# A change to a kernel

A Trainium2 kernel in raw Bass for eight cores. Each change is traced through the code before it is run; then its result is given, and at the end why.

## The inputs

From the reference program:

~~~python
D_MODEL = 1024
BATCH = 16
SEQ = 2048
DEPTH = 2
GRID_W = 64
CTX_LEN = 256
N_EVEN = (DEPTH + 1) // 2
N_ODD = DEPTH // 2
A_WIDTH = D_MODEL // 2
DIFF_HEADS = 4
DIFF_DH = 64
DIFF_VDIM = 2 * DIFF_DH
DIFF_QK = DIFF_HEADS * 2 * DIFF_DH
B_WIDTH = DIFF_HEADS * DIFF_VDIM
EVEN_IN = 3 * A_WIDTH + 2 * DIFF_QK + B_WIDTH
EVEN_MIX = A_WIDTH + B_WIDTH
C_WIDTH = D_MODEL // 2
C_GROUPS = 4
C_GROUP_DIM = C_WIDTH // C_GROUPS
NA_HEADS = 8
NA_DH = 64
D_WIDTH = NA_HEADS * NA_DH
ODD_IN = C_WIDTH + 3 * D_WIDTH
ODD_MIX = C_WIDTH + D_WIDTH
NA_KR_MAX = 8
NA_KC = 16
D_FF = 2816
N_EXPERTS = 8
TOP_K = 2
D_FF_EXPERT = 3584
ROPE_THETA = 10000.0
LN_EPS = 1e-5
RMS_EPS = 1e-5
Q_BLOCK = 128
NEG_INF = -1e30
DEEPNORM_ALPHA = (2 * DEPTH) ** 0.25
DEEPNORM_BETA = (8 * DEPTH) ** -0.25
kernel_name = 'hybrid_diffusion_conv_diffattn_fnet_natten_moe'
def setup_inputs(seed: int = 0) -> dict:
    key = jax.random.key(seed)
    ks = jax.random.split(key, 32)
    d = D_MODEL
    beta = DEEPNORM_BETA
    def nrm(k, shape, scale):
        return jax.random.normal(k, shape, jnp.float32) * scale
    return {
        'x': nrm(ks[0], (BATCH, SEQ, d), 1.0),
        'c': nrm(ks[1], (BATCH, d), 1.0),
        'ctx': nrm(ks[2], (BATCH, CTX_LEN, d), 1.0),
        'c_ctx': nrm(ks[3], (d,), 1.0),
        'w_mod': nrm(ks[4], (DEPTH, d, 6 * d), d ** -0.5),
        'b_mod': nrm(ks[5], (DEPTH, 6 * d), 0.02),
        'ln_g': 1.0 + nrm(ks[6], (DEPTH, 2, d), 0.02),
        'ln_b': nrm(ks[7], (DEPTH, 2, d), 0.02),
        'e_w_in': nrm(ks[8], (N_EVEN, d, EVEN_IN), d ** -0.5),
        'e_conv': nrm(ks[9], (N_EVEN, 3, A_WIDTH), 3 ** -0.5),
        'e_lam_q1': nrm(ks[10], (N_EVEN, DIFF_DH), 0.1),
        'e_lam_k1': nrm(ks[11], (N_EVEN, DIFF_DH), 0.1),
        'e_lam_q2': nrm(ks[12], (N_EVEN, DIFF_DH), 0.1),
        'e_lam_k2': nrm(ks[13], (N_EVEN, DIFF_DH), 0.1),
        'e_subln_g': 1.0 + nrm(ks[14], (N_EVEN, DIFF_VDIM), 0.02),
        'e_w_o': nrm(ks[15], (N_EVEN, EVEN_MIX, d), beta * EVEN_MIX ** -0.5),
        'e_ffn_gate': nrm(ks[16], (N_EVEN, d, D_FF), d ** -0.5),
        'e_ffn_up': nrm(ks[17], (N_EVEN, d, D_FF), d ** -0.5),
        'e_ffn_down': nrm(ks[18], (N_EVEN, D_FF, d), beta * D_FF ** -0.5),
        'o_w_in': nrm(ks[19], (N_ODD, d, ODD_IN), d ** -0.5),
        'o_rpb': nrm(ks[20], (N_ODD, NA_HEADS, 2 * NA_KR_MAX - 1, 2 * NA_KC - 1), 0.1),
        'o_w_o': nrm(ks[21], (N_ODD, ODD_MIX, d), beta * ODD_MIX ** -0.5),
        'o_router': nrm(ks[22], (N_ODD, d, N_EXPERTS), d ** -0.5),
        'o_exp_gate': nrm(ks[23], (N_ODD, N_EXPERTS, d, D_FF_EXPERT), d ** -0.5),
        'o_exp_up': nrm(ks[24], (N_ODD, N_EXPERTS, d, D_FF_EXPERT), d ** -0.5),
        'o_exp_down': nrm(ks[25], (N_ODD, N_EXPERTS, D_FF_EXPERT, d), beta * D_FF_EXPERT ** -0.5),
    }
~~~

## The kernel

This version passes the check below. Parts that the changes do not touch are left out, as marked.

~~~python
import contextlib
import itertools
import math
import numpy as np
import ml_dtypes
import concourse.bass as bass
import concourse.mybir as mybir
from concourse.ap import AP
from concourse.bass_utils import run_bass_kernel_spmd
F32 = mybir.dt.float32
BF16 = mybir.dt.bfloat16
I32 = mybir.dt.int32
# ... lines 13 to 17 left out
D = 1024
L = 2048
LC = 256
TT = L + LC
NT = TT // 128
DEPTH = 2
ALPHA = (2 * DEPTH) ** 0.25
LN_EPS = 1e-5
# ... lines 26 to 28 left out
N_EXP = 8
D_FFE = 3584
GRID_W = 64
CHE = D_FFE // 128
NGRP = CHE // 4
TM = 512
MAXROW = 4096 + TM
class Sched:
# ... lines 37 to 39 left out
        self.ops = []
        self._stack = []
    def op(self, eng, fn, reads=(), writes=(), tile=None, alts=None):
        self.ops.append(dict(eng=eng, fn=fn, reads=tuple(reads), writes=tuple(writes),
                             dma=False, semkey=None, barrier=False, tile=tile, alts=alts))
    def dma(self, queue, fn, reads=(), writes=(), semkey=None, free=False, tile=None, pace=None):
        assert semkey is not None
        self.ops.append(dict(eng=queue, fn=fn, reads=tuple(reads), writes=tuple(writes),
                             dma=True, semkey=semkey, barrier=False, free=free, tile=tile, alts=(fn, fn), pace=pace))
    def capture(self):
        self._stack.append(self.ops)
        self.ops = []
    def end_capture(self):
        c = self.ops
        self.ops = self._stack.pop()
        return c
    def extend_interleaved(self, lists):
        n = max(len(l) for l in lists)
        for i in range(n):
            for l in lists:
                if i < len(l):
                    self.ops.append(l[i])
    def barrier(self, fn):
        self.ops.append(dict(eng="dve", fn=fn, reads=(), writes=(), dma=False, semkey=None,
                             barrier=True))
    def run(self):
        nc = self.nc
        ops = self.ops
# ... lines 68 to 147 left out
                key = ("dma", o["semkey"])
# ... lines 149 to 154 left out
        before = {}
# ... lines 156 to 166 left out
        waited = {e: {} for e in self.ENGS}
# ... lines 168 to 176 left out
                if key[0] == "dma" and issued.get(key, 0) > val and not (o["dma"] and ("dma", o["semkey"]) == key):
                    print("SCHED WARNING: partial DMA-sem wait", key, val, issued[key], "op", i, o["eng"])
            if o["dma"]:
                issued[("dma", o["semkey"])] = sig[i][1]
# ... lines 181 to 187 left out
        with contextlib.ExitStack() as st:
# ... lines 189 to 194 left out
            def make(engname):
                def emit(eng, items, mode):
                    for (i, wl) in items:
                        for key, val in wl:
                            eng.wait_ge(sems[key], val)
                        o = ops[i]
                        fn = o["fn"] if mode == 3 else (o["alts"][mode - 1] if mode else None)
                        s = sig[i]
                        if fn is None and s is None:
                            continue
                        inst = fn(eng) if fn is not None else eng.nop()
                        if s is not None:
                            assert inst is not None, "op %d returned no instruction" % i
                            inst.then_inc(sems[s[0]], s[2])
                def bulk(eng, items, tile):
                    pre = dict(before[tile])
                    for _, wl in items:
                        for key, val in wl:
                            if key[0] == "dma" and sigop[(key, val)] < first[tile]:
                                pre[key] = max(val, pre.get(key, 0))
                    for key, val in pre.items():
                        eng.wait_ge(sems[key], val)
                    ns = sum(1 for i, _ in items if sig[i] is not None)
                    if ns:
                        self.tick(engname, eng).then_inc(sems[("eng", engname)], ns)
                    post = {}
                    for _, wl in items:
                        for key, val in wl:
                            post[key] = max(val, post.get(key, 0))
                    for key, val in post.items():
                        if val > pre.get(key, 0) and key != ("eng", engname):
                            eng.wait_ge(sems[key], val)
                def body(eng):
                    for n_, (tile, grp) in enumerate(itertools.groupby(streams[engname], key=lambda x: ops[x[0]].get("tile"))):
                        items = list(grp)
                        if tile is None:
                            emit(eng, items, 3)
# ... lines 232 to 250 stand in the diff
            block.vector(make("dve"))
            block.gpsimd(make("pool"))
            block.sync(make("sp"))
def host_consts():
# ... lines 255 to 258 left out
    row = (t // GRID_W).astype(np.float32)
# ... lines 260 to 297 left out
def flat_ap(t, offset, dims):
    return AP(t, offset, [list(d) for d in dims])
class K:
    def __init__(self, NB=2, stop=None, dumps=()):
        self.NB = NB
        self.R = NB + 1
# ... lines 304 to 307 left out
        self.S = Sched(nc)
        self.T = {}
        T = self.T
        T["x"] = nc.dram_tensor("x", [NB, L, D], F32, kind="ExternalInput")
        T["c"] = nc.dram_tensor("c", [NB, D], F32, kind="ExternalInput")
        T["ctx"] = nc.dram_tensor("ctx", [NB, LC, D], F32, kind="ExternalInput")
# ... lines 314 to 320 left out
        T["hs"] = nc.dram_tensor("hs", [N_EXP * MAXROW * D * 2], U8, kind="Internal")
# ... lines 322 to 334 left out
        T["modv"] = nc.dram_tensor("modv", [2, self.R, 6144], F32, kind="Internal")
        T["xres"] = nc.dram_tensor("xres", [NB, TT, D], F32, kind="Internal")
# ... lines 337 to 344 left out
    def view(self, off, shape, dt):
        esz = 4 if dt == F32 else 2
        nel = int(np.prod(shape))
        nb = nel * esz
        assert off % 4 == 0 and off + nb <= self.ARENA_BYTES, (off, nb, self.ARENA_BYTES)
        a = self.arena[:, off // 2: (off + nb) // 2]
        if dt == F32:
            a = a.bitcast(F32)
        if len(shape) == 2:
            a = a.rearrange("p (a b) -> p a b", a=shape[0])
        elif len(shape) == 3:
            a = a.rearrange("p (a b c) -> p a b c", a=shape[0], b=shape[1])
        return a
# ... lines 358 to 365 left out
    def phase_barrier(self):
        bt = self.bar_tile
        self.S.barrier(lambda e: e.memset(bt[:, 0:1], 0.0))
    def build(self):
        nc = self.nc
        S = self.S
        self.final_reads = []
        with contextlib.ExitStack() as st:
            self.hfm = st.enter_context(nc.sbuf_tensor("hfm", [128, 8, TT], BF16))
# ... lines 375 to 381 left out
            NG = self.NB * 4
# ... lines 383 to 393 left out
            self.rslot = st.enter_context(nc.sbuf_tensor("rslot", [128, NG, 8], U32))
            self.rp = st.enter_context(nc.sbuf_tensor("rp", [128, NG, 2, 4], F32))
            self.mtf = st.enter_context(nc.sbuf_tensor("mtf", [128, 8, 32], F32))
            self.mtg = st.enter_context(nc.sbuf_tensor("mtg", [128, 4, 32], F32))
            self.mti = st.enter_context(nc.sbuf_tensor("mti", [128, 16, 32], I32))
            self.rpadu = st.enter_context(nc.sbuf_tensor("rpadu", [128, 4, 8], U32))
            self.zt = st.enter_context(nc.sbuf_tensor("zt", [128, 1024], BF16))
# ... lines 401 to 406 left out
            S.dma("sp", lambda e: e.dma_start(out=self.ident[:], in_=T["ident"].ap()), writes=["ident"], semkey="c_ident")
            S.dma("sp", lambda e: e.dma_start(out=self.ones[:], in_=T["ones"].ap()), writes=["ones"], semkey="c_ones")
            S.dma("sp", lambda e: e.dma_start(out=self.trist[:], in_=T["trist"].ap()), writes=["trist"], semkey="c_trist")
# ... lines 410 to 434 left out
    def mod_list(self, i, ngs, offs, obm, omo, bank):
        S, T, R = self.S, self.T, self.R
        ps = self.psum
        nw = len(offs)
        wm = [self.view(o, (8, 512), F32) for o in offs]
# ... lines 440 to 446 left out
            S.dma("sp", lambda e: e.dma_start(out=wm[k], in_=wsrc), writes=[("wm", k)], semkey=("wm", k))
# ... lines 448 to 450 left out
                  writes=[("bmod", k)], semkey=("bmod", k))
        def group(n):
# ... lines 453 to 467 left out
            S.dma("sp", lambda e: e.dma_start(out=T["modv"].ap()[i][:, ng * 512:(ng + 1) * 512], in_=mo[0:R, :]),
                  reads=[("mo", k2)], writes=[("modv", i, ng)], semkey=("modv", k2))
# ... lines 470 to 481 left out
    def phase_mod(self):
        S, T, R, NB = self.S, self.T, self.R, self.NB
        self.phase_barrier()
        cT = self.view(0, (8, R), F32)
        scT = self.scT
        for r in range(R):
            if r < NB:
                src = flat_ap(T["c"], r * D, [[1, 128], [128, 8], [1, 1]])
            else:
                src = flat_ap(T["c_ctx"], 0, [[1, 128], [128, 8], [1, 1]])
            S.dma("sp", lambda e, src=src, r=r: e.dma_start(out=cT[:, :, r:r + 1], in_=src,
                                                          allow_slow_non_contiguous=True),
# ... lines 494 to 500 stand in the diff
        for n_, nm in enumerate(("e_lam_q1", "e_lam_k1", "e_lam_q2", "e_lam_k2")):
# ... lines 502 to 519 left out
        S.dma("sp", lambda e: e.dma_start(out=sm[:, 10:11], in_=flat_ap(T["e_subln_g"], 0, [[1, 128], [1, 1]])),
# ... lines 521 to 528 stand in the diff
        src = flat_ap(T["modv"], (layer * self.R + row) * 6144 + j * 1024, [[0, 128], [1, 1024]])
        self.S.dma("sp", lambda e: e.dma_start(out=slot_ap, in_=src), reads=[("modv", layer, 2 * j), ("modv", layer, 2 * j + 1)],
                   writes=[key], semkey=key)
    def bc_load_ln(self, slot_ap, key, name, layer, s):
        T = self.T
        src = flat_ap(T[name], (layer * 2 + s) * 1024, [[0, 128], [1, 1024]])
        self.S.dma("sp", lambda e: e.dma_start(out=slot_ap, in_=src), writes=[key], semkey=key)
    def modulate_transpose(self, xt, xkey, sc, sckey, sh, shkey, tmp, tmpkey, hb, hbkey, t, banks, h32=None, h32key=None):
        S = self.S
        ps = self.psum
# ... lines 539 to 547 left out
        for half in range(2):
# ... lines 549 to 563 left out
        S = self.S
# ... lines 565 to 569 left out
        ec = self.epsc(LN_EPS)
# ... lines 571 to 579 left out
    def epsc(self, val):
        if not hasattr(self, "_eps"):
            self._eps = {}
        if val not in self._eps:
            col = 16 + len(self._eps)
            ap = self.small[:, col:col + 1]
            self.S.op("dve", lambda e: e.memset(ap, float(val)), writes=[("epsc", col)])
            self._eps[val] = (ap, ("epsc", col))
        return self._eps[val][0]
# ... lines 589 to 592 left out
A_SCR = 36864
# ... lines 594 to 597 left out
A_WB = 126976
# ... lines 599 to 601 left out
    self.bc = [self.view(A_BC + i * 4096, (1024,), F32) for i in range(6)]
    self.work = [self.view(A_WORK + i * 4096, (1024,), F32) for i in range(6)]
    self.hb = [self.view(A_HB + i * 2048, (1024,), BF16) for i in range(2)]
K.common_views = _k_common_views
def _tile_src(self, b, t):
    T = self.T
# ... lines 608 to 610 left out
K.tile_src = _tile_src
# ... lines 612 to 614 left out
    mv = self.small[:, base + 12:base + 16]
    return st, mv
K.stats_views = _stats_views
def _tm_tile(self, b, layer, t, mode, wr_b=None, wo=None):
    S, T = self.S, self.T
    ps = self.psum
    r = t % 2
    X, Y, W = self.work[r], self.work[2 + r], self.work[4 + r]
    kX, kY, kW = ("wX", r), ("wY", r), ("wW", r)
# ... lines 624 to 626 left out
    bc = self.bc
    if mode == "s1" or (mode == "s3" and layer == 0):
        src, rk = self.tile_src(b, t), []
    else:
        src, rk = T["xres"].ap()[b, t * 128:(t + 1) * 128, :], [("xres", b, t)]
    S.dma("sp", lambda e: e.dma_start(out=X, in_=src), reads=rk, writes=[kX], semkey=kX)
# ... lines 633 to 656 left out
        st_, mv = self.stats_views(r)
# ... lines 658 to 661 left out
        ec = self.epsc(LN_EPS)
# ... lines 663 to 679 left out
                  reads=[kY], writes=[("xres", b, t)], semkey=("xres_st", r))
# ... lines 681 to 686 left out
    for half in range(2):
        bank = min(2 * r + half, 2) if (mode == "s3" and layer == 0) else 2 * r + half
        def tr(e, half=half, bank=bank):
# ... lines 690 to 699 left out
K.tm_tile = _tm_tile
def _tm_phase(self, b, layer, mode, wr_b=None, wo=None):
    S = self.S
    kinds = ("ctx", "lat") if (layer == 0) else ("lat",)
    for kind in kinds:
        row = self.NB if kind == "ctx" else b
        tiles = list(range(0, 2)) if kind == "ctx" else list(range(2, NT))
# ... lines 707 to 718 left out
        for i in range(0, len(tiles), 2):
            lists = []
# ... lines 721 to 728 left out
                self.route_group(b, i // 4)
# ... lines 730 to 746 stand in the diff
    S = self.S
# ... lines 748 to 759 left out
K.load_wst = _load_wst
def _precast(self, n):
    S, T = self.S, self.T
    ngu = N_EXP * NGRP
    nd = N_EXP * 2
    for _ in range(n):
# ... lines 766 to 769 left out
        if i >= nd:
            i -= nd
            S.dma("pool", lambda e, i=i: e.dma_start(out=T["wgub"].ap().bitcast(BF16)[i * 1048576:(i + 1) * 1048576].rearrange("(a b) -> a b", b=2048),
                                                     in_=T["wgu"].ap()[i].rearrange("p (a b) -> (p a) b", b=2048)),
                  writes=[("wgub", i)], semkey="pc", free=True, pace="pe")
# ... lines 775 to 779 left out
K.precast = _precast
def _proj_fm(self, wst, wkeys, t0, size, bank):
    ps = self.psum
# ... lines 783 to 788 left out
K.proj_fm = _proj_fm
def _rsqrt_act(self, out, in_, scale, epsval, rkeys, wkey, tmp, tmpkey):
    S = self.S
    ec = self.epsc(epsval)
# ... lines 793 to 795 left out
K.rsqrt_act = _rsqrt_act
def _merge_lists(self, lists):
    tot = [len(l) for l in lists]
    pos = [0] * len(lists)
# ... lines 800 to 812 left out
K.merge_lists = _merge_lists
# ... lines 814 to 820 left out
    S, T = self.S, self.T
    ps = self.psum
# ... lines 823 to 848 left out
    S.dma("sp", lambda e: e.dma_start(out=ropec, in_=T["ropec"].ap()), writes=["ropec"], semkey="ropec")
    S.dma("sp", lambda e: e.dma_start(out=ropes, in_=T["ropes"].ap()), writes=["ropes"], semkey="ropes")
# ... lines 851 to 891 left out
        l0 = t0 - 256
        co, si = ropec[:, l0:l0 + 512], ropes[:, l0:l0 + 512]
# ... lines 894 to 935 left out
        b1 = c_bank()
# ... lines 937 to 968 left out
K.l0_proj = _l0_proj
NZD = 9
NET = 12
def _l0_attn(self, b):
    S, T = self.S, self.T
    ps = self.psum
# ... lines 975 to 989 left out
    lt = take(2048, (512,), F32)
# ... lines 991 to 1119 left out
    for n in range(NI):
# ... lines 1121 to 1123 left out
        if n in starts:
            si = starts.index(n)
            if si == 17:
# ... lines 1127 to 1132 stand in the diff
            elif si < 18:
                self.precast(1)
        rest(n)
    self.dump("mixattn_b%d" % b, mix[:, 4:8, :], (128, 4, TT), BF16, [("mixa", hd, ti) for hd in range(4) for ti in range(5)])
K.l0_attn = _l0_attn
K.s2_l0 = _s2_l0
# ... lines 1139 to 1141 left out
K.wo_view = _wo_view
def _wo_prefetch(self, b, layer):
    S, T = self.S, self.T
    wo = self.wo_view(layer)
    wname = "e_w_o" if layer == 0 else "o_w_o"
    S.dma("pool", lambda e: e.dma_start(out=wo[:, :, :], in_=T[wname].ap()[0].rearrange("(k p) n -> p k n", p=128)),
          writes=[("wo", b, layer)], semkey="wo", free=True, pace="pe")
K.wo_prefetch = _wo_prefetch
def _s3(self, b, layer):
    S, T = self.S, self.T
    ps = self.psum
    self.phase_barrier()
    self.common_views()
    mix = self.mix
    wo = self.wo_view(layer)
# ... lines 1157 to 1162 stand in the diff
        N = [bc[3], bc[4]]
        idf = self.view(A_HB, (128,), F32)
        fo = A_HB + 512
        fm = [self.view(fo + i * 32, (8,), F32) for i in range(10)]
        fg, fb = fm[0], fm[1]
    else:
        N = [self.view(63488 + i * 4096, (1024,), F32) for i in range(2)]
        W = [self.view(122880 + i * 4096, (1024,), F32) for i in range(2)]
# ... lines 1171 to 1173 left out
        self.hb8 = [self.view(A_SCR + 10240 + i * 2048, (1024,), BF16) for i in range(8)]
    def xload(i):
# ... lines 1176 to 1178 left out
        if layer == 0:
            src, rk = self.tile_src(b, t), []
        else:
            src, rk = T["xres"].ap()[b, t * 128:(t + 1) * 128, :], [("xres", b, t)]
        S.dma("sp", lambda e: e.dma_start(out=X[i % 3], in_=src), reads=rk, writes=[("tX", i % 3)], semkey=("tX", i % 3))
# ... lines 1184 to 1191 left out
    if layer == 0:
        for k_, (nm, off, rk) in enumerate((("ln_g", 0, []), ("ln_b", 0, []),
                                            ("modv", self.NB * 6144 + 4096, [("modv", 0, 8), ("modv", 0, 9)]), ("modv", self.NB * 6144 + 3072, [("modv", 0, 6), ("modv", 0, 7)]),
# ... lines 1195 to 1201 stand in the diff
            S.op("dve", lambda e, sc=sc, Bk=Bk: e.tensor_tensor(out=Bk, in0=fb, in1=sc, op=ALU.mult), reads=[("fm", 1), ("fm", 2 + 2 * kd)], writes=[("fm", 7 + 2 * kd)])
            S.op("dve", lambda e, sh=sh, Bk=Bk: e.tensor_tensor(out=Bk, in0=Bk, in1=sh, op=ALU.add), reads=[("fm", 7 + 2 * kd), ("fm", 3 + 2 * kd)], writes=[("fm", 7 + 2 * kd)])
# ... lines 1204 to 1208 left out
    def mmA(i):
        t = tiles[i]
        for n_ in range(2):
# ... lines 1212 to 1215 left out
                return ins
# ... lines 1217 to 1223 stand in the diff
            S.op("dve", lambda e, n_=n_, bank=bank: e.tensor_tensor(out=y[:, n_ * 512:(n_ + 1) * 512], in0=ps[:, bank, :], in1=g[:, n_ * 512:(n_ + 1) * 512], op=ALU.mult),
                 reads=[("ps", bank), kg], writes=[kY])
        S.op("dve", lambda e: e.scalar_tensor_tensor(out=y, in0=X[i % 3], scalar=ALPHA, in1=y, op0=ALU.mult, op1=ALU.add),
             reads=[("tX", i % 3), kY], writes=[kY])
        st_, mv = self.stats_views(i % 2)
        sk = ("lnstats", i % 2)
        for hf in range(2):
            S.op("dve", lambda e, hf=hf: e.bn_stats(out=st_[:, hf, :], in_=y[:, hf * 512:(hf + 1) * 512]), reads=[kY], writes=[(sk, hf)])
        S.op("dve", lambda e: e.bn_aggr(out=mv[:, 0:2], in_=st_[:, :, :]), reads=[(sk, 0), (sk, 1)], writes=[(sk, "mv")])
    def actA(i):
        st_, mv = self.stats_views(i % 2)
        sk = ("lnstats", i % 2)
        ec = self.epsc(LN_EPS)
        S.op("act", lambda e: e.activation(out=mv[:, 2:3], in_=mv[:, 1:2], func=AF.Ln, bias=ec, scale=1.0),
             reads=[(sk, "mv"), self.eps_key(LN_EPS)], writes=[(sk, "ln")])
        S.op("act", lambda e: e.activation(out=mv[:, 3:4], in_=mv[:, 2:3], func=AF.Exp, scale=-0.5), reads=[(sk, "ln")], writes=[(sk, "rstd")])
# ... lines 1240 to 1246 stand in the diff
        S.op("act", lambda e: e.activation(out=N[i % 2], in_=y, func=AF.Identity, bias=nmr, scale=mv[:, 3:4]),
# ... lines 1248 to 1258 stand in the diff
            S.op("dve", lambda e: e.tensor_tensor(out=w, in0=w, in1=bc[4], op=ALU.add), reads=[kW, ("bc", 4)], writes=[kW])
    def tr(i):
        src, ks = (N[i % 2], ("tN", i % 2)) if layer == 0 else (W[i % 2], ("tW", i % 2))
        for half in range(2):
# ... lines 1263 to 1271 left out
        for half in range(2):
# ... lines 1273 to 1289 left out
    def logits(i):
        lt = tiles[i] - 2
# ... lines 1292 to 1295 left out
        S.op("pe", mm, reads=[("thT", i % 2, 0), ("thT", i % 2, 1), "wr32"], writes=[("ps", 3)])
# ... lines 1297 to 1302 stand in the diff
        if ok(s_ - 1):
# ... lines 1304 to 1324 left out
        if ok(s_):
# ... lines 1326 to 1338 stand in the diff
    if layer == 0:
        self.dump("hfm2_l%d_b%d" % (layer, b), self.hfm[:, :, :], (128, 8, TT), BF16, self.hfm_keys(0, TT))
K.s3 = _s3
def _router_tile(self, h32, hkey, wr_b, lt, junk, junkkey, r):
    S = self.S
    ps = self.psum
# ... lines 1345 to 1349 left out
    for half in range(2):
        bank = 4 + 2 * r + half
        def trl(e, half=half, bank=bank):
# ... lines 1353 to 1362 left out
        n_ = 0
# ... lines 1364 to 1370 left out
K.router_tile = _router_tile
def _bcast_last(ap, n):
    return ap.unsqueeze(2).to_broadcast([ap.shape[0], ap.shape[1], n])
def _moe_init(self):
    S = self.S
    S.op("dve", lambda e: e.memset(self.rmask[:, :, :], 1.0), writes=["rmask"])
    S.op("dve", lambda e: e.memset(self.rmask[:, :, 0:1], 0.0), reads=["rmask"], writes=["rmask"])
    for e_ in range(N_EXP):
        S.op("dve", lambda e, e_=e_: e.memset(self.ebase[:, e_:e_ + 1], float(e_ * MAXROW)), writes=[("ebase", e_)])
    S.op("dve", lambda e: e.tensor_copy(out=self.rpos[:, :], in_=self.ebase[:, :]),
         reads=[("ebase", e_) for e_ in range(N_EXP)], writes=["rpos"])
# ... lines 1382 to 1389 stand in the diff
    S.op("dve", lambda e: e.tensor_scalar(out=pf, in0=self.rpos[:, :], scalar1=ps[:, 4, 0:1], scalar2=None, op0=ALU.add),
         reads=["rpos", ("ps", 4)], writes=["rpad"])
# ... lines 1392 to 1405 stand in the diff
    ps = self.psum
    G = b * 4 + g
# ... lines 1408 to 1437 left out
    tot, inc, pos = self.rtot, self.rinc, self.rpos
# ... lines 1439 to 1449 left out
    S.op("dve", lambda e: e.tensor_tensor(out=inc[:, :, :], in0=oh[:, :, :, :].rearrange("p k t e -> p (k t) e"),
# ... lines 1451 to 1462 stand in the diff
    f, g_, ti = self.mtf, self.mtg, self.mti
# ... lines 1464 to 1480 left out
    ex, rw = g_[:, 1, :], g_[:, 2, :]
# ... lines 1482 to 1501 left out
    def emit(slot, src, srck, mul, add):
# ... lines 1503 to 1512 stand in the diff
    S.op("dve", lambda e: e.tensor_scalar(out=zz, in0=zz, scalar1=self.rpos[:, 7:8], scalar2=None, op0=ALU.mult), reads=["mzz", "rpos"], writes=["mzz"])
# ... lines 1514 to 1519 stand in the diff
# ... lines 1520 to 1528 left out
    for e_ in range(N_EXP):
# ... lines 1530 to 1534 left out
K.moe_table = _moe_table
def _moe(self):
    S, T = self.S, self.T
# ... lines 1538 to 1544 stand in the diff
    hid = self.view(o, (CHE, 512), BF16)
# ... lines 1546 to 1568 left out
    hsk = [("hs", G, k, t) for G in range(self.NB * 4) for k in range(2) for t in range(4)]
    def loads_g(i, gr):
        w = wg[(i * NGRP + gr) % 3]
        S.dma("sp", lambda e: dyn(e, 1 + gr, i, T["wgub"], 128 * 16384, lambda a: e.dma_start(
            out=w.rearrange("p a b c -> p (a b c)").bitcast(U8), in_=a.rearrange("(p f) -> p f", p=128))),
              tile=i, reads=[("mtt", 1 + gr), ("mtt", 15)] + pck, writes=[("mwg", (i * NGRP + gr) % 3)], semkey=("mwg", (i * NGRP + gr) % 3))
    def loads_d(i, n_):
        S.dma("sp", lambda e: dyn(e, 8 + n_, i, T["wdnb"], 128 * CHE * 1024, lambda a: e.dma_start(
            out=wd[n_].rearrange("p a b -> p (a b)").bitcast(U8), in_=a.rearrange("(p f) -> p f", p=128))),
              tile=i, reads=[("mtt", 8 + n_), ("mtt", 15)] + pck, writes=[("mwd", n_)], semkey=("mwd", n_))
# ... lines 1579 to 1585 stand in the diff
            for s_ in range(4):
# ... lines 1587 to 1619 left out
        for s_ in range(4):
# ... lines 1621 to 1641 left out
    for s_ in range(4):
        S.op("dve", lambda e, s_=s_: e.memset(yo[s_], 0.0), writes=[("myo", s_, 0), ("myo", s_, 1)])
# ... lines 1644 to 1649 stand in the diff
    loads_d(0, 1)
# ... lines 1651 to 1653 left out
        for gr in range(NGRP):
# ... lines 1655 to 1660 left out
        for n_ in range(2):
# ... lines 1662 to 1666 left out
def _combine(self):
    S, T = self.S, self.T
    self.phase_barrier()
    NBUF = 6
# ... lines 1671 to 1675 left out
    bufs = []
# ... lines 1677 to 1683 left out
    tiles = [(b, lt) for b in range(self.NB) for lt in range(16)]
    mvs = [self.mtf[:, i:i + 1, :].rearrange("p a b -> p (a b)") for i in range(NBUF)]
    def loads(n):
        b, lt = tiles[n]
        r = n % NBUF
        X, Y1, Y2, Z = bufs[r]
        G, t4 = b * 4 + lt // 4, lt % 4
        S.dma("sp", lambda e: e.dma_start(out=X, in_=T["xres"].ap()[b, 256 + lt * 128:256 + (lt + 1) * 128, :]), writes=[("cX", r)], semkey=("cX", r))
        for k, Y in ((0, Y1), (1, Y2)):
# ... lines 1693 to 1707 stand in the diff
        S.op("dve", lambda e: e.scalar_tensor_tensor(out=Z, in0=X, scalar=ALPHA, in1=Z, op0=ALU.mult, op1=ALU.add),
             reads=[("cX", r), ("cZ", r)], writes=[("cZ", r)])
# ... lines 1710 to 1740 stand in the diff
    S, T = self.S, self.T
    ps = self.psum
    self.phase_barrier()
# ... lines 1744 to 1753 left out
    X = [take(4096, (1024,), F32) for _ in range(2)]
    Y = [take(4096, (1024,), F32) for _ in range(2)]
    W = [take(4096, (1024,), F32) for _ in range(2)]
# ... lines 1757 to 1759 left out
    NG = NCF // 2
    fk = [("wfgub", i) for i in range(NG)] + [("wfdb", q) for q in range(4)]
    def loads_g(n):
        T_, gr = n // NG, n % NG
# ... lines 1764 to 1855 left out
    for ti, (t0, size) in enumerate(TOK_TILES):
        bo = 2 if ti == 0 else 5
        for c in range(NCF):
# ... lines 1859 to 1870 left out
            if c % 2 == 1:
# ... lines 1872 to 1877 stand in the diff
                bank = 4 + n_
# ... lines 1879 to 1888 left out
            if s_ == size // 128 - 1:
# ... lines 1890 to 1896 stand in the diff
K.ffn_l0 = _ffn_l0
def _precast_ffn(self, n):
    S, T = self.S, self.T
    for _ in range(n):
# ... lines 1901 to 1904 left out
        if i < NCF // 2:
            S.dma("pool", lambda e, i=i: e.dma_start(out=T["wfgub"].ap()[i].rearrange("p (a b) -> (p a) b", b=2048),
                                                     in_=T["wfgu"].ap()[i].rearrange("p (a b) -> (p a) b", b=2048)),
                  writes=[("wfgub", i)], semkey="pf", free=True, pace="pe")
        else:
            q = i - NCF // 2
            S.dma("pool", lambda e, q=q: e.dma_start(out=T["wfdb"].ap()[q].rearrange("p (a b) -> (p a) b", b=1408),
                                                     in_=T["wfd"].ap()[q].rearrange("p (a b) -> (p a) b", b=1408)),
                  writes=[("wfdb", q)], semkey="pf", free=True, pace="pe")
# ... lines 1914 to 2121 left out
    def mul(n):
        u = units[n]
        if u["ra"] is None:
            return
        es = n % 4
        tb = u["j"] % 2
        rows = list(range(u["ra"], u["ra"] + u["nr"]))
        segs = []
        for kind, sel in (("F", [r for r in rows if r < 4]), ("I", [r for r in rows if 4 <= r <= 28]), ("F", [r for r in rows if r > 28])):
            if sel:
                segs.append((kind, sel[0], len(sel)))
        for kind, r0, nr in segs:
            c0 = (r0 - u["ra"]) * 64
            uu = r0 - 2 * u["kb"]
            tab, off = (TF[tb], (uu + 6) * 64) if kind == "F" else (TI[tb], (uu + 3) * 64)
            assert off >= 0 and off + nr * 64 <= (896 if kind == "F" else 576)
            S.op("dve", lambda e, c0=c0, nr=nr, tab=tab, off=off: e.tensor_tensor(
                out=E[es][:, :, c0:c0 + nr * 64], in0=E[es][:, :, c0:c0 + nr * 64], in1=tab[:, :, off:off + nr * 64], op=ALU.mult),
                reads=[("E", es), ("T" + kind, tb)], writes=[("E", es)])
# ... lines 2141 to 2251 left out
~~~

## The check

Each version is built for the chip and then run in the instruction-level simulator with its race detector on. The run must end, and the outputs must be finite and agree with the reference within bounds. A version can fail by a data race, a semaphore race, a deadlock, NaN or inf, wrong values, a read of memory that it has not written, or a refusal by the build. The simulator fills memory that was never written with NaN and refuses most reads of bytes that still belong to an earlier tile. The race detector takes semaphore waits and drains, with what follows from them, as order. Queue order serves between TensorE's matmuls and transposes, except in the row-tile case below; on another engine it does not order a compute instruction's write after an earlier compute instruction's read, whatever the distance. It also counts as data races, when nothing orders them, two engines on one PSUM bank and 32-partition quadrant, reads included; two matmuls from different row tiles of one tiling mode into one bank and quadrant; and two Pool instructions in which different Q7 cores both read or both write the same 16 partitions, the cores being counted from each operand's start partition. A wait on an engine's compute instruction covers its earlier compute instructions. Most reads of SBUF or PSUM bytes last written under another tensor's name are refused, padding included.

## Change 1, to the kernel above

~~~diff
--- before.py
+++ after.py
@@ -232,19 +232,19 @@
                             continue
                         with eng.register("md_%s_%d" % (engname, n_)) as r:
                             eng.reg_load(r, self.mode_ap(tile))
-                            with eng.If_eq(r, 3):
-                                emit(eng, items, 3)
+                            with eng.If_eq(r, 0):
+                                if engname == "sp":
+                                    emit(eng, items, 0)
+                                else:
+                                    bulk(eng, items, tile)
                             with eng.Else():
-                                with eng.If_eq(r, 2):
-                                    emit(eng, items, 2)
+                                with eng.If_eq(r, 3):
+                                    emit(eng, items, 3)
                                 with eng.Else():
-                                    with eng.If_eq(r, 1):
+                                    with eng.If_eq(r, 2):
+                                        emit(eng, items, 2)
+                                    with eng.Else():
                                         emit(eng, items, 1)
-                                    with eng.Else():
-                                        if engname == "sp":
-                                            emit(eng, items, 0)
-                                        else:
-                                            bulk(eng, items, tile)
                 return body
             block.tensor(make("pe"))
             block.scalar(make("act"))
@@ -494,7 +494,7 @@
                   writes=[("cT", r)], semkey="cT")
         S.op("act", lambda e: e.activation(out=scT[:, :, :], in_=cT[:, :, :], func=AF.Silu),
              reads=[("cT", r) for r in range(R)], writes=["scT"])
-        ml = self.mod_list(0, [0, 1, 2, 3], [4096 + j * 16384 for j in range(4)], 69632, 73728, 7)
+        ml = self.mod_list(0, list(range(12)), [4096 + j * 16384 for j in range(4)], 69632, 143360, 7)
         S.ops.extend(ml[0])
         sm = self.small
         lq = self.view(1024, (4, 64), F32)
@@ -521,8 +521,9 @@
               writes=["gsc0"], semkey="gsc0")
         S.op("dve", lambda e: e.tensor_scalar(out=sm[:, 9:10], in0=sm[:, 10:11], scalar1=1.0 - LAM_INIT0, scalar2=None, op0=ALU.mult),
              reads=["gsc0"], writes=["gsc"])
-        for l in ml[1:]:
+        for l in ml[1:5]:
             S.ops.extend(l)
+        self.ml = ml[5:]
         self.dump("small", sm[:, :], (128, 64), F32, ["gsc", "neglam"])
     def bc_load(self, slot_ap, key, layer, row, j):
         T = self.T
@@ -730,17 +731,17 @@
 K.tm_phase = _tm_phase
 def _s1(self, b):
     S = self.S
-    self.phase_barrier()
+    if b > 0:
+        if self.stop and self.stop.startswith("l0"):
+            self.phase_barrier()
+            self.common_views()
+            self.tm_phase(b, 0, "s1")
+        return
     self.common_views()
-    if b > 0:
-        self.tm_phase(b, 0, "s1")
-        return
     S.capture()
     self.tm_phase(b, 0, "s1")
     main = S.end_capture()
-    mods = self.mod_list(0, list(range(4, 12)), [j * 16384 for j in range(4)], 65536, 69632, 7)
-    S.ops.extend(mods[0])
-    self.merge_lists([[[o] for o in main], mods[1:]])
+    self.merge_lists([[[o] for o in main], self.ml])
 K.s1 = _s1
 TOK_TILES = [(0, 256)] + [(256 + i * 512, 512) for i in range(4)]
 def _load_wst(self, dst, dkey, wap, col0, ncols=128, swap=False):
@@ -1127,6 +1128,7 @@
                 self.wo_prefetch(b, 0)
             if b == 0:
                 if si < 8:
+                    self.zero_first(si)
                     self.precast_ffn(2)
                 elif si % 2 == 0:
                     self.precast(1)
@@ -1157,6 +1159,11 @@
     bc = self.bc
     X = [self.work[i] for i in range(3)]
     Y = [self.work[3 + i] for i in range(3)]
+    if layer == 0:
+        Y += [self.view(143360 + i * 4096, (1024,), F32) for i in range(3)]
+    elif b == 1:
+        Y += [self.view(131584 + i * 4096, (1024,), F32) for i in range(2)]
+    NY = len(Y)
     tiles = list(range(0 if layer == 0 else 2, NT))
     NTL = len(tiles)
     if layer == 0:
@@ -1195,7 +1202,7 @@
                                             ("modv", b * 6144 + 4096, [("modv", 0, 8), ("modv", 0, 9)]), ("modv", b * 6144 + 3072, [("modv", 0, 6), ("modv", 0, 7)]))):
             S.dma("sp", lambda e, k_=k_, nm=nm, off=off: e.dma_start(out=fm[k_].unsqueeze(2), in_=flat_ap(T[nm], off, [[1, 128], [128, 8], [1, 1]]),
                                                                     allow_slow_non_contiguous=True),
-                  reads=rk, writes=[("fm", k_)], semkey=("fm", k_))
+                  reads=rk, writes=[("fm", k_)], semkey=("cout", k_))
         for kd in range(2):
             sc, sh, Gk, Bk = fm[2 + 2 * kd], fm[3 + 2 * kd], fm[6 + 2 * kd], fm[7 + 2 * kd]
             S.op("dve", lambda e, sc=sc, Gk=Gk: e.tensor_tensor(out=Gk, in0=fg, in1=sc, op=ALU.mult), reads=[("fm", 0), ("fm", 2 + 2 * kd)], writes=[("fm", 6 + 2 * kd)])
@@ -1217,7 +1224,7 @@
             S.op("pe", mmo, reads=[("wo", b, layer)], writes=[("ps", bank)])
     def dveA(i):
         t = tiles[i]
-        y, kY = Y[i % 3], ("tY", i % 3)
+        y, kY = Y[i % NY], ("tY", i % NY)
         g, kg = (bc[5], ("bc", 5)) if t < 2 else (bc[0], ("bc", 0))
         for n_ in range(2):
             bank = 4 + 2 * (i % 2) + n_
@@ -1240,7 +1247,7 @@
     def norm(i):
         st_, mv = self.stats_views(i % 2)
         sk = ("lnstats", i % 2)
-        y, kY = Y[i % 3], ("tY", i % 3)
+        y, kY = Y[i % NY], ("tY", i % NY)
         nmr = self.nmr[:, i % 2:i % 2 + 1]
         S.op("dve", lambda e: e.scalar_tensor_tensor(out=nmr, in0=mv[:, 0:1], scalar=-1.0, in1=mv[:, 3:4], op0=ALU.mult, op1=ALU.mult),
              reads=[(sk, "mv"), (sk, "rstd")], writes=[(sk, "nmr")])
@@ -1248,11 +1255,11 @@
              reads=[kY, (sk, "rstd"), (sk, "nmr")], writes=[("tN", i % 2)])
     def dveB(i):
         t = tiles[i]
-        y, kY, n, kN = Y[i % 3], ("tY", i % 3), N[i % 2], ("tN", i % 2)
+        y, kY, n, kN = Y[i % NY], ("tY", i % NY), N[i % 2], ("tN", i % 2)
         S.op("dve", lambda e: e.tensor_tensor(out=y, in0=n, in1=bc[1], op=ALU.mult), reads=[kN, ("bc", 1)], writes=[kY])
         S.op("dve", lambda e: e.tensor_tensor(out=y, in0=y, in1=bc[2], op=ALU.add), reads=[kY, ("bc", 2)], writes=[kY])
         S.dma("sp", lambda e: e.dma_start(out=T["xres"].ap()[b, t * 128:(t + 1) * 128, :], in_=y),
-              reads=[kY], writes=[("xres", b, t)], semkey=("xres_st", i % 3))
+              reads=[kY], writes=[("xres", b, t)], semkey=(("xres_st", i % NY) if i % NY < 3 else ("cX", i % NY)))
         if layer == 1:
             w, kW = W[i % 2], ("tW", i % 2)
             S.op("dve", lambda e: e.tensor_tensor(out=w, in0=y, in1=bc[3], op=ALU.mult), reads=[kY, ("bc", 3)], writes=[kW])
@@ -1297,6 +1304,32 @@
         S.op("dve", lambda e: e.tensor_copy(out=self.rlg[:, lt % 4, :], in_=ps[:, 3, 0:8]), reads=[("ps", 3)], writes=[("rlg", lt % 4)])
         if lt % 4 == 3:
             self.route_group(b, lt // 4)
+    merged = layer == 1 and b == 0 and self.NB > 1
+    if merged:
+        x1 = [self.view(131584 + i * 4096, (1024,), F32) for i in range(2)]
+        h1 = [self.view(161024 + i * 2048, (1024,), BF16) for i in range(2)]
+        c1 = [bc[5], self.view(156928, (1024,), F32)]
+    def s1_load(u):
+        if u in (0, 2):
+            row = self.NB if u == 0 else b + 1
+            for q, j in ((0, 1), (1, 0)):
+                src = flat_ap(T["modv"], row * 6144 + j * 1024, [[0, 128], [1, 1024]])
+                S.dma("sp", lambda e, q=q, src=src: e.dma_start(out=c1[q], in_=src), writes=[("b1", q)], semkey=("bmod", q))
+        S.dma("sp", lambda e: e.dma_start(out=x1[u % 2], in_=self.tile_src(b + 1, u)), writes=[("x1", u % 2)], semkey=("wm", u % 2))
+    def s1_dve(u):
+        xx, kx = x1[u % 2], ("x1", u % 2)
+        S.op("dve", lambda e: e.tensor_tensor(out=xx, in0=xx, in1=c1[0], op=ALU.mult), reads=[kx, ("b1", 0)], writes=[kx])
+        S.op("dve", lambda e: e.tensor_tensor(out=h1[u % 2], in0=xx, in1=c1[1], op=ALU.add), reads=[kx, ("b1", 1)], writes=[("h1", u % 2)])
+    def s1_tr(u):
+        for half in range(2):
+            def tr1(e, half=half):
+                for kk in range(4):
+                    k = half * 4 + kk
+                    ins = e.matmul(ps[:, 3, kk * 128:(kk + 1) * 128], h1[u % 2][:, k * 128:(k + 1) * 128], self.ident[:, :], start=True, stop=True)
+                return ins
+            S.op("pe", tr1, reads=[("h1", u % 2), "ident"], writes=[("ps", 3)])
+            S.op("act", lambda e, half=half: e.copy(out=self.hfm[:, half * 4:(half + 1) * 4, u * 128:(u + 1) * 128], in_=ps[:, 3, :].rearrange("p (a b) -> p a b", a=4)),
+                 reads=[("ps", 3)], writes=[("hfm", u, half)])
     def step(s_):
         def ok(i):
             return 0 <= i < NTL
@@ -1326,13 +1359,20 @@
             actA(s_)
             if (layer == 1 or b == 1) and s_ % 3 == 1:
                 self.precast(1)
+        if merged:
+            if 0 <= s_ - 1 < NT:
+                s1_dve(s_ - 1)
+            if 0 <= s_ - 2 < NT:
+                s1_tr(s_ - 2)
+            if s_ < NT:
+                s1_load(s_)
     if b == 0 and layer == 0:
         S.capture()
     for s_ in range(NTL + 4):
         step(s_)
     if b == 0 and layer == 0:
         main = S.end_capture()
-        mods = self.mod_list(1, list(range(12)), [A_SCR, A_WB, A_WB + 16384], (53248, 71680), 159744, 3)
+        mods = self.mod_list(1, list(range(12)), [A_SCR, A_WB], (53248, 71680), 159744, 3)
         S.ops.extend(mods[0])
         self.merge_lists([[[o] for o in main], mods[1:]])
     self.dump("xres_l%d_b%d" % (layer, b), T["xres"].ap()[b], (TT, D), F32, [("xres", b, t) for t in tiles])
@@ -1382,8 +1422,8 @@
     for i in range(32):
         S.op("dve", lambda e, i=i: e.memset(self.iot[:, i:i + 1], float(i)), writes=[("iot", i)])
     S.op("dve", lambda e: e.memset(self.zt[:, :], 0.0), writes=["zfill"])
-def _pad_rows(self):
-    S, T = self.S, self.T
+def _pad_index(self):
+    S = self.S
     ps = self.psum
     S.op("pe", lambda e: e.matmul(ps[:, 4, 0:1], self.trist[:, :], self.ones[:, 0:1], start=True, stop=True), reads=["trist", "ones"], writes=[("ps", 4)])
     pf = self.rtot[:, :, 0:1].rearrange("p a b -> p (a b)")
@@ -1392,14 +1432,24 @@
     pu = self.rpadu
     for j in range(4):
         S.op("dve", lambda e, j=j: e.tensor_scalar(out=pu[:, j, :], in0=pf, scalar1=float(j * 128), scalar2=None, op0=ALU.add), reads=["rpad"], writes=[("rpu", j)])
+K.pad_index = _pad_index
+def _pad_rows(self):
+    S, T = self.S, self.T
+    pu = self.rpadu
     self.padk = []
     for e_ in range(N_EXP):
         for j in range(4):
             S.dma("pool", lambda e, j=j, e_=e_: e.indirect_dma_start(
                 T["hs"].ap().bitcast(BF16).rearrange("(r d) -> r d", d=D), bass.IndirectOffsetOnAxis(ap=pu[:, j, e_:e_ + 1], axis=0), self.zt[:, :], None),
-                reads=[("rpu", j), "zfill"], writes=[("pad", e_, j)], semkey=("scat", e_ % 2, j))
+                reads=[("rpu", j), "zfill", ("mhg", 0)], writes=[("pad", e_, j)], semkey=("scat", e_ % 2, j))
             self.padk.append(("pad", e_, j))
 K.pad_rows = _pad_rows
+def _zero_first(self, q):
+    S, T = self.S, self.T
+    hz = flat_ap(T["hs"], q * MAXROW * D * 2, [[4 * 2 * D, 128], [2 * D, 4], [1, 2 * D]]).bitcast(BF16)
+    src = self.zt[:, :].unsqueeze(1).to_broadcast([128, 4, 1024])
+    S.dma("sp", lambda e: e.dma_start(out=hz, in_=src), reads=["zfill"], writes=[("hsz", q)], semkey="hsz", free=True, pace="pe")
+K.zero_first = _zero_first
 K.moe_init = _moe_init
 def _route_group(self, b, g):
     S, T = self.S, self.T
@@ -1451,12 +1501,13 @@
                                           in1=tot[:, :, :].rearrange("p e k -> p k e"), op=ALU.mult), reads=["rtot", ("roh", 0), ("roh", 1), "rinc"], writes=["rinc"])
     S.op("dve", lambda e: e.tensor_reduce(out=self.rslf[:, :], in_=inc[:, :, :], axis=AX.X, op=ALU.add), reads=["rinc"], writes=["rslf"])
     S.op("dve", lambda e: e.tensor_copy(out=self.rslot[:, G, :], in_=self.rslf[:, :]), reads=["rslf"], writes=[("rslot", G)])
+    hz = [("hsz", q) for q in range(N_EXP)] if G == 0 else []
     for k in range(2):
         for t in range(4):
             hb = self.hb8[(2 + g * 4 + t) % 8]
             S.dma("pool", lambda e, k=k, t=t, hb=hb: e.indirect_dma_start(
                 T["hs"].ap().bitcast(BF16).rearrange("(r d) -> r d", d=D), bass.IndirectOffsetOnAxis(ap=self.rslot[:, G, k * 4 + t:k * 4 + t + 1], axis=0), hb, None),
-                reads=[("hb8", (2 + g * 4 + t) % 8), ("rslot", G)], writes=[("hs", G, k, t)], semkey=("scat", G % 2, k * 4 + t))
+                reads=[("hb8", (2 + g * 4 + t) % 8), ("rslot", G)] + hz, writes=[("hs", G, k, t)], semkey=("scat", G % 2, k * 4 + t))
 K.route_group = _route_group
 def _moe_table(self):
     S = self.S
@@ -1503,10 +1554,6 @@
         S.op("dve", lambda e: e.tensor_scalar(out=v, in0=src, scalar1=float(mul), scalar2=float(add), op0=ALU.mult, op1=ALU.add),
              reads=[srck], writes=["mtv"])
         S.op("dve", lambda e: e.tensor_copy(out=ti[:, slot, :], in_=v), reads=["mtv"], writes=[("mtt", slot)])
-    for gr in range(NGRP):
-        emit(1 + gr, ex, "mex", NGRP * 128 * 16384, gr * 128 * 16384)
-    for n_ in range(2):
-        emit(8 + n_, ex, "mex", 2 * 128 * CHE * 1024, n_ * 128 * CHE * 1024)
     nz, zz = h_[:, 2, :], h_[:, 3, :]
     S.op("dve", lambda e: e.tensor_scalar(out=nz, in0=h_[:, 0, :], scalar1=1.0, scalar2=None, op0=ALU.min), reads=["mth"], writes=["mnz"])
     S.op("dve", lambda e: e.tensor_scalar(out=zz, in0=nz, scalar1=-1.0, scalar2=1.0, op0=ALU.mult, op1=ALU.add), reads=["mnz"], writes=["mzz"])
@@ -1514,6 +1561,11 @@
     S.op("dve", lambda e: e.tensor_tensor(out=rw, in0=rw, in1=nz, op=ALU.mult), reads=["mrw", "mnz"], writes=["mrw"])
     S.op("dve", lambda e: e.tensor_tensor(out=rw, in0=rw, in1=zz, op=ALU.add), reads=["mrw", "mzz"], writes=["mrw"])
     emit(10, rw, "mrw", D * 2, 0)
+    self.pad_index()
+    for gr in range(NGRP):
+        emit(1 + gr, ex, "mex", NGRP * 128 * 16384, gr * 128 * 16384)
+    for n_ in range(2):
+        emit(8 + n_, ex, "mex", 2 * 128 * CHE * 1024, n_ * 128 * CHE * 1024)
     dl = g_[:, 1, 8:16]
     S.op("dve", lambda e: e.tensor_tensor(out=dl, in0=end, in1=n, op=ALU.subtract), reads=["mt", "mex"] + [("mtt", 8 + n_) for n_ in range(2)], writes=["mdl"])
     S.op("dve", lambda e: e.scalar_tensor_tensor(out=dl, in0=dl, scalar=float(TM), in1=self.ebase[:, :], op0=ALU.mult, op1=ALU.subtract),
@@ -1538,7 +1590,6 @@
     ps = self.psum
     self.precast(10000)
     self.phase_barrier()
-    self.pad_rows()
     self.moe_table()
     NTM = self.NTM
     o = 0
@@ -1579,7 +1630,7 @@
     def load_h(i):
         S.dma("pool", lambda e: dyn(e, 10, i, T["hs"], TM * D * 2, lambda a: e.dma_start(
             out=hg[i % 2][:, :, :].bitcast(U8), in_=a.rearrange("(s p d) -> p s d", p=128, d=2 * D))),
-              reads=[("mtt", 10)] + hsk + self.padk, writes=[("mhg", i % 2)], semkey=("mhg", i % 2))
+              reads=[("mtt", 10)] + hsk + (self.padk if i else []), writes=[("mhg", i % 2)], semkey=("mhg", i % 2))
     def trans(i, k2, tile=None):
         bank = 6 + k2 % 2
         def tr(e):
@@ -1644,6 +1695,7 @@
     for eg in ("pe", "act", "dve", "sp"):
         S.op(eg, lambda e: e.nop(), reads=md)
     load_h(0)
+    self.pad_rows()
     for gr in range(3):
         loads_g(0, gr)
     loads_d(0, 0)
@@ -1693,15 +1745,22 @@
             S.dma("pool", lambda e, k=k, Y=Y: e.indirect_dma_start(
                 Y, None, T["ys"].ap()[:, :], bass.IndirectOffsetOnAxis(ap=self.rslot[:, G, k * 4 + t4:k * 4 + t4 + 1], axis=0)),
                 reads=[], writes=[("cY", k, r)], semkey=("cY", k, r))
-    def comp(n):
+    ec = self.epsc(LN_EPS)
+    def mulA(n):
         b, lt = tiles[n]
         r = n % NBUF
         X, Y1, Y2, Z = bufs[r]
         G, t4 = b * 4 + lt // 4, lt % 4
-        p1, p2 = self.rp[:, G, 0, t4:t4 + 1], self.rp[:, G, 1, t4:t4 + 1]
+        p1 = self.rp[:, G, 0, t4:t4 + 1]
+        S.op("act", lambda e: e.mul(out=Y1, in_=Y1, mul=p1), reads=[("cY", 0, r)], writes=[("cY", 0, r)])
+    def dveA(n):
+        b, lt = tiles[n]
+        r = n % NBUF
+        X, Y1, Y2, Z = bufs[r]
+        G, t4 = b * 4 + lt // 4, lt % 4
+        p2 = self.rp[:, G, 1, t4:t4 + 1]
         mv = mvs[r]
         st_ = mv[:, 0:12].rearrange("p (a b) -> p a b", a=2)
-        S.op("act", lambda e: e.mul(out=Y1, in_=Y1, mul=p1), reads=[("cY", 0, r)], writes=[("cY", 0, r)])
         S.op("dve", lambda e: e.scalar_tensor_tensor(out=Y2, in0=Y2, scalar=p2, in1=Y1, op0=ALU.mult, op1=ALU.add),
              reads=[("cY", 0, r), ("cY", 1, r)], writes=[("cY", 1, r)])
         S.op("dve", lambda e: e.tensor_tensor(out=Z, in0=Y2, in1=bcs[2 + b], op=ALU.mult), reads=[("cY", 1, r), ("cbc", 2 + b)], writes=[("cZ", r)])
@@ -1710,31 +1769,45 @@
         for hf in range(2):
             S.op("dve", lambda e, hf=hf: e.bn_stats(out=st_[:, hf, :], in_=Z[:, hf * 512:(hf + 1) * 512]), reads=[("cZ", r)], writes=[("cst", r, hf)])
         S.op("dve", lambda e: e.bn_aggr(out=mv[:, 12:14], in_=st_), reads=[("cst", r, 0), ("cst", r, 1)], writes=[("cmv", r)])
-        ec = self.epsc(LN_EPS)
+    def actA(n):
+        r = n % NBUF
+        mv = mvs[r]
         S.op("act", lambda e: e.activation(out=mv[:, 14:15], in_=mv[:, 13:14], func=AF.Ln, bias=ec, scale=1.0), reads=[("cmv", r)], writes=[("cln", r)])
         S.op("act", lambda e: e.activation(out=mv[:, 15:16], in_=mv[:, 14:15], func=AF.Exp, scale=-0.5), reads=[("cln", r)], writes=[("crs", r)])
+    def norm(n):
+        r = n % NBUF
+        Z = bufs[r][3]
+        mv = mvs[r]
         S.op("dve", lambda e: e.scalar_tensor_tensor(out=mv[:, 16:17], in0=mv[:, 12:13], scalar=-1.0, in1=mv[:, 15:16], op0=ALU.mult, op1=ALU.mult),
              reads=[("cmv", r), ("crs", r)], writes=[("cnm", r)])
         S.op("act", lambda e: e.activation(out=Z, in_=Z, func=AF.Identity, bias=mv[:, 16:17], scale=mv[:, 15:16]),
              reads=[("cZ", r), ("crs", r), ("cnm", r)], writes=[("cZ", r)])
+    def dveB(n):
+        b, lt = tiles[n]
+        r = n % NBUF
+        Z = bufs[r][3]
         S.op("dve", lambda e: e.tensor_tensor(out=Z, in0=Z, in1=bcs[0], op=ALU.mult), reads=[("cZ", r), ("cbc", 0)], writes=[("cZ", r)])
         S.op("dve", lambda e: e.tensor_tensor(out=Z, in0=Z, in1=bcs[1], op=ALU.add), reads=[("cZ", r), ("cbc", 1)], writes=[("cZ", r)])
         S.dma("sp", lambda e: e.dma_start(out=T["out"].ap()[b, lt * 128:(lt + 1) * 128, :], in_=Z), reads=[("cZ", r)], writes=[("out", b, lt)],
               semkey=("cout", r))
         self.final_reads.append(("out", b, lt))
     N = len(tiles)
-    for n in range(min(4, N)):
+    for n in range(4):
         loads(n)
-    for i in range(0, N, 2):
-        lists = []
-        for n in (i, i + 1):
-            S.capture()
-            comp(n)
-            lists.append(S.end_capture())
-        S.extend_interleaved(lists)
-        for n in (i + 4, i + 5):
-            if n < N:
-                loads(n)
+    mulA(0)
+    for n in range(N + 1):
+        if n >= 1:
+            norm(n - 1)
+        if n + 1 < N:
+            mulA(n + 1)
+        if n < N:
+            dveA(n)
+        if n >= 1:
+            dveB(n - 1)
+        if n < N:
+            actA(n)
+        if n + 4 < N:
+            loads(n + 4)
 K.combine = _combine
 NCF = D_FF // 128
 def _ffn_l0(self, b):
@@ -1872,6 +1945,7 @@
                 loads_g(gn + 4)
                 gn += 1
             advance(3.44 * size / 512)
+        self.precast(1 + b)
         for s_ in range(size // 128):
             t = t0 // 128 + s_
             for n_ in range(2):
@@ -1890,7 +1964,6 @@
                 for q in range(4):
                     loads_d(ti + 1, q)
             advance(9.46)
-        self.precast(1 + b)
     advance(1000.0)
     self.dump("xres5_b%d" % b, T["xres"].ap()[b], (TT, D), F32, [("xres", b, t) for t in range(2, NT)])
     self.dump("hfm5_b%d" % b, self.hfm[:, :, :], (128, 8, TT), BF16, self.hfm_keys(0, TT))
~~~

### Trace

1. Hunks in order.
- 232: `If_eq` nesting reordered; register `r`.
- 494, 521: `mod_list(0, ...)` takes 12 groups, `omo` 143360; `ml[1:5]` emitted, `ml[5:]` kept.
- 730: `_s1` loses `phase_barrier` for b=0 and is skipped for b>0.
- 1127, 1392b: new `zero_first(si)`, SP DMA from `zt` into `hs`, semkey `"hsz"`.
- 1157 to 1248: `Y` grows to NY=6 (layer 0) or 5 (layer 1, b=1); `fm` semkey becomes `("cout", k_)`; stores use `("cX", i % NY)` where `i % NY` is 3 or more and keep `("xres_st", i % NY)` below that.
- 1297, 1326: stage 1 of b+1 merged into s3 (layer 1, b=0): `x1`, `h1`, `c1`, bank 3, `hfm`; layer-1 `mod_list` drops one buffer.
- 1382, 1392a, 1503, 1514, 1538, 1579, 1644: `pad_index` moves into `moe_table`; `pad_rows` moves after `load_h(0)`, which loses `padk`.
- 1451: scatters of G=0 read `hsz`.
- 1693, 1710: `comp` split into five stages.
- 1872, 1890: `precast` moved.

2. Branches. r=0 gives `emit(...,0)` or `bulk`; 3 and 2 map as before; the last Else gives mode 1. For r in 0..3 the mapping is the same.

3. Barrier removed in `_s1`. The `wm` buffers span 4096 to 4096+4·16384 = 69632, `obm` starts at 69632, `omo` at 143360. `cT` at 0 and `lq` at 1024 (1024 bytes) lie below 4096. Does stage 1 overlap them? `A_BC`, `A_WORK`, `A_HB` are left out. Stage 1 loads `modv` through `bc_load`, which reads `("modv", layer, 2*j)`; j=0,1 are groups 0..3. The old call emitted `ml[0]` plus `ml[1:]` for four groups; `ml[0:5]` covers at least those, so the writers precede the readers. Bank 7 serves the mods; s1 uses `2 * r + half`, banks 0..3. These are disjoint.

4. `zero_first`. Expert stride is 4608·2048 bytes. The pattern `[[8192,128],[2048,4],[1,2048]]` names rows 0..511 of expert q once each. The source takes partitions from dim 0 and repeats with step 0 in a later dim; the Trainium skill, "DMA: Bandwidth & Descriptors", allows a source to repeat. After the bitcast both sides are bf16, so SP needs no cast. `zt` is written under `"zfill"` in `moe_init`; its call site is left out. Eight DMAs share `"hsz"`, values 16..128. The G=0 scatters read all eight keys, so the wait is 128, the full count, which no partial set of increments meets. Scatters of G=1..7 carry no `hz`, but the Pool sequencer passes the wait for 128 before it issues them, and the data has landed by then.

5. `load_h(0)` without `padk`. Tile 0 with `nz`=1 reads 512 rows from `rw`; if that is expert 0, row 0, the rows are zeroed by step 4 and overwritten by scatters, covered by `hsk`. With `nz`=0, `rw = rpos[7]`, rows that `pad_rows` fills; with 4096 tokens per core and top-2 over 8 experts, tile 0 being empty is improbable, if it can happen at all. The lines that form `rw` are left out. Do the pads overwrite rows tile 0 reads? `reads=[..., ("mhg", 0)]` makes each pad wait for `load_h(0)` to complete. Later tiles read `padk`; `loads_g` touches no `hs`.

6. `pad_index` inside `moe_table`. It writes bank 4, `rtot` (key `rpad`) and `rpadu`, after the barrier. The table's printed buffers are `mtf`, `mtg`, `mti`; `h_` is defined in a left-out line. `dl` overwrites part of `ex` and reads `("mtt", 8 + n_)`; those emits still precede it. The emits chain through `"mtv"`.

7. Extra `Y` buffers. Layer 0: 143360 to 155648. Old third `wm`: 126976+16384 = 143360 to 159744, now dropped. `A_WB` ends at 143360; `omo` is 159744; `W` ends at 131072. The range is freed exactly. Layer 1, b=1: 131584 to 139776, the same bytes as `x1`, which exists only for b=0; `phase_barrier` opens each s3. Tile i=3 takes `Y[3]`, i=6 `Y[0]`, i=17 `Y[5]`; all three stages use `i % NY`.

8. Reused semkeys. `("cX", 3..5)` and `("cout", 0..5)` belong to combine on SP; `("wm", k)` and `("bmod", k)` belong to `mod_list` on SP. Each key maps to one buffer per phase, so one DMA is in flight: the next store from `Y[3]` follows DVE writes that wait for the earlier one. `fm` has six sources, k_=0..5, matching NBUF=6. `x1[u%2]` reload waits for `s1_dve(u-2)`, which waited for the load. Across phases the barrier's treatment of DMAs is in left-out lines.

9. Merged loop counts. NTL=16, s_ runs 0..19. Loads u=0..17, `s1_dve` at s_=1..18, `s1_tr` at s_=2..19. All 18 tiles complete. At s_=2 `s1_dve(1)` is recorded before `s1_load(2)`, so the reload of `c1` follows its last ctx reader through `("b1", q)`. `h1[0]`: written at s_=1, read at s_=2, rewritten at s_=3, after `s1_tr(0)`. Row offset `row * 6144` is layer 0, j=1 multiplies and j=0 adds, matching the scale-at-4096, shift-at-3072 pattern. These loads carry no `modv` key, but that data was stored phases earlier. `bc[5]` is read by `dveA` only for t<2, and layer 1 starts at t=2.

10. Bank 3 is shared with `logits`. Sequence: `tr1` half 0, ACT copy, `tr1` half 1, ACT copy, next step's `mm`, DVE copy. Every access is keyed `("ps", 3)` and each read follows its own write, so ACT and DVE are separated by a PE write that waits for the earlier reader. Four `start=True` matmuls on disjoint columns do not accumulate, which the Trainium skill, "PSUM — Partial Sum Buffer", describes as safe. The banks of layer-1 `tr(i)` are left out.

11. Is `hfm` free in s3 layer 1? The dump is taken only for layer 0, and layer 1 uses `thT` and `hb8`, which suggests it is. `c1[1]` spans 156928 to 161024, `h1` 161024 to 165120; `ARENA_BYTES` and the layer-1 `wo`, `mix` offsets are left out. The skipped s1 for b=1 is correct only if b=0 runs both layers first; the order is left out.

12. Combine, N=32, NBUF=6. n=0: `mulA(1)`, `dveA(0)`, `actA(0)`, `loads(4)`. n=2: `loads(6)` overwrites slot 0, whose X and Y were last read by `dveA(0)`; keys `cX`, `cY` order it. n=6: `dveA(6)` writes `Z[0]` after the store of tile 0 through `cZ`, and writes `mv` after `norm(0)`, whose reads precede `dveB(0)`. n=31: `mulA` skipped; n=32: `norm(31)`, `dveB(31)`. `mulA(n+1)` needs `loads(n+1)`, recorded at step n-3 or in the prologue. `epsc` is cached from earlier use. Each tile gets every stage once.

13. `precast` moves before the down loop, with the same count per tile; `precast(10000)` finishes the rest.

14. Weighing. No printed line shows a fault. The riskiest new access is `load_h(0)` reading `hs` without `padk`; `zero_first` with `+ hz` closes the unwritten rows, and `("mhg", 0)` in the pad reads closes the overwrite. Remaining exposure lies in unseen arena offsets (steps 3, 11), which could surface as a data race. The forecast is a pass.

Verdict before the run: it passes the check (chance of passing: 66 in 100).

### Result

The version passed the check. It also gave the right result on a Trainium2 chip.

## Why change 1 passed

A near version failed with a data race:

~~~text
RaceCondition: Single-core race (core 0)
WRITE(hs) without proper synchronization with prior op READ(hs) that updates s117 to 16, but this WRITE only waited on s117 >= 0. Both are SDMA packets (numbered per (queue, engine) ring, over the whole run, in the order their producers registered them): prior is packets on SWDGE queue 0 (qPoolDynamic) engines 0,1,2,3,4,5,6,7,8,9,10,11,12,13,14,15 (#199 on engine 0); current is packet #200 on SWDGE queue 0 (qPoolDynamic) engine 0: one is a single packet on engine 0 and the other is sprayed over several engines, of which that one is not known to move, alone, the bytes both touch, so no ring pos [cut]
[cut]
~~~

From that version to this one:

~~~diff
--- before.py
+++ after.py
@@ -1442,5 +1442,5 @@
             S.dma("pool", lambda e, j=j, e_=e_: e.indirect_dma_start(
                 T["hs"].ap().bitcast(BF16).rearrange("(r d) -> r d", d=D), bass.IndirectOffsetOnAxis(ap=pu[:, j, e_:e_ + 1], axis=0), self.zt[:, :], None),
-                reads=[("rpu", j), "zfill"], writes=[("pad", e_, j)], semkey=("scat", e_ % 2, j))
+                reads=[("rpu", j), "zfill", ("mhg", 0)], writes=[("pad", e_, j)], semkey=("scat", e_ % 2, j))
             self.padk.append(("pad", e_, j))
 K.pad_rows = _pad_rows
~~~

The change moves `self.pad_rows()` to after `load_h(0)` and drops `padk` from that load: `(self.padk if i else [])`. Tile 0's 512-row read of `hs` and the 32 pad scatters into `hs` (8 experts × 4) are then issued back to back on the Pool queue. A pad starts at `rpos`, so it can fall inside the rows that tile 0 reads.

The line that holds it is `reads=[("rpu", j), "zfill", ("mhg", 0)]`. `load_h(0)` writes `("mhg", 0)`, so each pad waits for that DMA's full semaphore count before it is issued.

The near version lacks that key. Its message names a `WRITE(hs)` that "only waited on s117 >= 0" against a `READ(hs)` that "updates s117 to 16", packets #200 and #199 on SWDGE queue 0. The added key is the only difference between the two versions, and the one DMA before the pads that writes it is `load_h(0)`. So the read is `load_h(0)`, s117 is the semaphore of `("mhg", 0)`, and the write is a pad, by its packet number probably the first.

The message says why the shared queue does not order this pair: one is a single packet on engine 0 and the other is sprayed over several engines; the Trainium skill, "DMA: Bandwidth & Descriptors", says that nothing orders DMAs across the 16 engines and that the ordering a kernel author has is the completion semaphore. For this pair the two agree. Before the change, `padk` in the load's reads gave the opposite order. `zero_first`, behind `+ hz`, zeroes the first 512 rows of each expert, which stand in for pads that now come after tile 0's read; no run of a version with the pads after that read and without it is shown.

The trace in hindsight. The forecast was right. Step 5 decided it: it asked whether the pads overwrite rows tile 0 reads and closed on `("mhg", 0)`; step 14 named that access as the riskiest. 

Steps 3 and 11 rested on left-out arena offsets, step 4 on the unseen `moe_init` call, step 5 on the unseen `rw` lines and an "improbable" empty tile 0, step 8 on the barrier's handling of DMAs, step 10 on unseen banks, step 11 on a guess about `hfm` and the phase order. The pass and the chip result settle these for the tested inputs; an empty tile 0 was likely not run.

To carry over. When a DRAM write is moved from before a DMA read of the same tensor to after it, check that the write now waits on the read's completion semaphore, since sharing a queue gives no order when the two spread their bytes differently over the engines, as here. Check also who writes the rows that the read used to get from the moved write.
